# A change to a kernel

A Trainium2 kernel in raw Bass. Each change is traced through the code before it is run; then its result is given, and at the end why.

## The inputs

From the reference program:

~~~python
D_MODEL = 1024
BATCH = 1
SEQ = 256
DEPTH = 1
DEC_BATCH = 8
DEC_SEQ = 1
PAST_LEN = 2048
PAGE_SIZE = 128
HEAD_DIM = 64
N_HEADS = D_MODEL // HEAD_DIM
H_SB = N_HEADS // 2
H_DIL = N_HEADS - H_SB
D_SB = H_SB * HEAD_DIM
D_DIL = H_DIL * HEAD_DIM
ROT_DIM = HEAD_DIM // 4
ROPE_THETA = 500000.0
DILATED_PATTERNS = ((128, 1), (512, 4), (2048, 16))
WIN_MAX = max(w for w, _ in DILATED_PATTERNS)
Q_BLOCK = 128
SB_BIAS_INIT = -6.0
PEER_HEADS = 8
PEER_N_KEYS = 128
PEER_N_EXPERTS = PEER_N_KEYS * PEER_N_KEYS
PEER_D_KEY = 256
PEER_TOPK = 16
TOK_BLOCK = 128
NORM_EPS = 1e-6
kernel_name = "hymba_stickbreak_dilated_peer_step"
_drawn_inputs = setup_inputs
def setup_inputs(seed: int = 0) -> dict:
    key = jax.random.key(seed)
    ks = jax.random.split(key, 24)
    n_pages = PAST_LEN // PAGE_SIZE
    n_used = DEC_BATCH * n_pages
    n_phys = n_used + max(1, n_used // 4)
    buf = min(WIN_MAX, PAST_LEN)
    d_in = 3 * D_SB + 3 * D_DIL
    def nrm(k, shape, scale=1.0):
        return scale * jax.random.normal(k, shape, jnp.float32)
    page_table = jax.random.permutation(ks[0], n_phys)[:n_used].reshape(DEC_BATCH, n_pages).astype(jnp.int32)
    return {
        "x_prompt": nrm(ks[1], (BATCH, SEQ, D_MODEL)),
        "x_sample": nrm(ks[2], (DEC_BATCH, DEC_SEQ, D_MODEL)),
        "cache_sb_k": nrm(ks[3], (DEPTH, n_phys, PAGE_SIZE, H_SB, HEAD_DIM)),
        "cache_sb_v": nrm(ks[4], (DEPTH, n_phys, PAGE_SIZE, H_SB, HEAD_DIM)),
        "cache_dil_k": nrm(ks[5], (DEPTH, DEC_BATCH, buf, H_DIL, HEAD_DIM)),
        "cache_dil_v": nrm(ks[6], (DEPTH, DEC_BATCH, buf, H_DIL, HEAD_DIM)),
        "page_table": page_table,
        "c_prompt": nrm(ks[7], (BATCH, D_MODEL)),
        "c_sample": nrm(ks[8], (DEC_BATCH, D_MODEL)),
        "w_ada": nrm(ks[9], (DEPTH, D_MODEL, 6 * D_MODEL), 0.5 * D_MODEL ** -0.5),
        "b_ada": nrm(ks[10], (DEPTH, 6 * D_MODEL), 0.02),
        "norm_mix": 1.0 + nrm(ks[11], (DEPTH, D_MODEL), 0.02),
        "w_in": nrm(ks[12], (DEPTH, D_MODEL, d_in), D_MODEL ** -0.5),
        "sb_bias": SB_BIAS_INIT + nrm(ks[22], (DEPTH, H_SB), 0.1),
        "norm_out_sb": 1.0 + nrm(ks[13], (DEPTH, D_SB), 0.02),
        "norm_out_dil": 1.0 + nrm(ks[14], (DEPTH, D_DIL), 0.02),
        "w_out": nrm(ks[15], (DEPTH, D_MODEL, D_MODEL), D_MODEL ** -0.5),
        "norm_ffn": 1.0 + nrm(ks[16], (DEPTH, D_MODEL), 0.02),
        "w_peer_q": nrm(ks[17], (DEPTH, D_MODEL, PEER_HEADS * PEER_D_KEY), D_MODEL ** -0.5),
        "peer_sub_keys": nrm(ks[18], (DEPTH, PEER_HEADS, 2, PEER_N_KEYS, PEER_D_KEY // 2), (PEER_D_KEY // 2) ** -0.5),
        "peer_u": nrm(ks[19], (DEPTH, PEER_N_EXPERTS, D_MODEL), D_MODEL ** -0.5),
        "peer_v": nrm(ks[20], (DEPTH, PEER_N_EXPERTS, D_MODEL), PEER_HEADS ** -0.5),
        "norm_final": 1.0 + nrm(ks[21], (D_MODEL,), 0.02),
    }
def setup_inputs(seed=0):
    import zlib
    import numpy as np
    out = dict(_drawn_inputs(seed))
    spreads = {}
    factors = {'norm_mix': 2.949,
     'norm_out_sb': 8.0,
     'norm_out_dil': 8.0,
     'norm_ffn': 7.263,
     'norm_final': 2.753}
    for name, (base, spread) in spreads.items():
        noise = np.random.default_rng([zlib.crc32(name.encode()), seed]).standard_normal(out[name].shape)
        drawn = base * np.exp(spread * noise) if base else spread * noise
        out[name] = __import__('jax').numpy.asarray(drawn.astype(out[name].dtype))
    for name, factor in factors.items():
        out[name] = (out[name] * factor).astype(out[name].dtype)
    return out
~~~

## The kernel

This version passes the check below. Parts that the changes do not touch are left out, as marked.

~~~python
import itertools
from contextlib import ExitStack
import numpy as np
import concourse.bass as bass
from concourse import mybir
F32 = mybir.dt.float32
I32 = mybir.dt.int32
U32 = mybir.dt.uint32
ALU = mybir.AluOpType
ACT = mybir.ActivationFunctionType
AX = mybir.AxisListType.X
P = 128
D = 1024
KC = D // P
SEQ = 256
NB = 8
NTOK = SEQ + NB
HD = 64
NH = 8
DG = NH * HD
NPG = 16
PAST = NPG * P
WC = 256
WSLOTS = 4
ADA_CH, QKV_CH, OUT_CH, PQ_CH = 6 * D // WC, 6 * DG // WC, D // WC, 2 * D // WC
QA, KA, QB_, KB_, VA, VB_ = (DG * n for n in range(6))
ROUNDS = 3
CHUNKS = ADA_CH + QKV_CH + OUT_CH + PQ_CH
KVP = 2
# ... lines 30 to 35 stand in the diff
QUADS = P // QUAD
NSLOT = 8
RSLOTS = 10
VECTORS = 6
PROMPT = NB
MID, FAR = 96, 64
UNITS = 2 * NH + 1
PAIRS = NB * NH
HALF = 8
GATE1, SHIFT2, SCALE2, GATE2 = range(4)
LATE = 2
X4, NF4, NY4 = range(VECTORS, VECTORS + 3)
EPS = 1e-6
SCALE = HD ** -0.5
LOWEST = -3.0e38
MASKED = -1.0e30
_CONST = {}
_at = 0
for _name, _n in (("ident", P), ("tri", P), ("ones", P), ("later", P), ("cnt", 384), ("dbias", 384),
                  ("scnt", 384), ("sbias", 384), ("rope", 48), ("hmask", DG), ("unit8", 64), ("gfold", P), ("hfold", P), ("rep8", P), ("fold8", QUAD), ("iota", TOPK)):
    _CONST[_name] = (_at, _n)
    _at += _n
NCONST = _at
def constants():
    c = np.zeros((P, NCONST), np.float32)
    def put(name, a):
        at, n = _CONST[name]
        c[:a.shape[0], at:at + n] = a.reshape(a.shape[0], n)
    p, f = np.arange(P)[:, None], np.arange(P)[None, :]
    put("ident", (p == f).astype(np.float32))
    put("tri", (p >= f).astype(np.float32))
    put("ones", np.ones((P, P), np.float32))
    put("later", (p < f).astype(np.float32))
    def count(d):
        d = np.asarray(d)
        return sum(((d >= 0) & (d <= w) & (d % s == 0)).astype(np.float32) for w, s in ((128, 1), (512, 4), (2048, 16)))
    cnt = np.concatenate([count(p - f), count(P + p - f), count(p - f)], 1)
    put("cnt", cnt)
    put("dbias", np.where(cnt > 0, 0.0, MASKED).astype(np.float32))
    mid, far = 512 - 4 * np.arange(MID), 2048 - 16 * np.arange(P - MID + FAR)
    taps = np.concatenate([P - np.arange(P), mid, far, [0], np.full(P - FAR - 1, -1)])
    scnt = np.tile(count(taps), (NB * NH, 1))
    put("scnt", scnt)
    put("sbias", np.where(scnt > 0, 0.0, MASKED).astype(np.float32))
    inv = np.float32(500000.0) ** (-np.arange(8, dtype=np.float32) / np.float32(8))
    pos = np.concatenate([np.arange(SEQ), np.full(P, PAST)]).astype(np.float32)
    ang = (pos[:, None] * inv[None, :]).astype(np.float32)
    rope = np.concatenate([np.cos(ang), np.sin(ang)], 1).reshape(3, P, 16).transpose(1, 0, 2)
    put("rope", np.ascontiguousarray(rope).astype(np.float32))
    row = np.arange(P)[:, None] % QUAD
    put("hmask", (row == (np.arange(DG) // HD)[None, :]).astype(np.float32))
    put("unit8", np.tile(np.eye(8, dtype=np.float32).reshape(1, 64), (P, 1)))
# ... lines 88 to 94 left out
class Count:
    def __init__(self, sem, base=0):
        self.sem, self.base, self.n = sem, base, 0
    def inc(self, instruction):
        instruction.then_inc(self.sem, 1)
# ... lines 100 to 102 left out
    def wait(self, eng):
        eng.wait_ge(self.sem, self.value())
def build(nc, A):
    ctx = ExitStack()
    with ctx:
        def sb(name, shape, dt=F32):
            return ctx.enter_context(nc.sbuf_tensor(name, shape, dt))
        def sem(name):
            return ctx.enter_context(nc.semaphore(name))
# ... lines 112 to 136 left out
        msk = sb("msk", [P, DG])
# ... lines 138 to 150 left out
        gmix, gmerge, gcol = (gcols[:, n * KC:(n + 1) * KC] for n in range(3))
        bias_row = gcols[:, 3 * KC:3 * KC + 1]
        place = gcols[:, 3 * KC + 1:3 * KC + 2]
        zrow = diag[0:NB * NH, 0:3, :].rearrange("p g n -> p (g n)")
        QKV = Qf[:, 0:2 * 6 * DG].rearrange("p (t n) -> p t n", t=2)
        hT = HT[:, :].rearrange("p (c n) -> p c n", c=KC)
        Rf = R[:, :, :].rearrange("p s n -> p (s n)")
        W = [R[:, s, :].rearrange("p (c n) -> p c n", c=KC) for s in range(WSLOTS)]
        WA = [R[:, s, :].rearrange("p (c n) -> p c n", c=2) for s in range(WSLOTS)]
        KV = [Rf[:, at * 1024:(at + 1) * 1024].rearrange("p (g n) -> p g n", g=KVP) for at in (8, 9, 10, 11, 16, 17, 18, 19)]
        m_flat, h_flat = (a[:, :, :].rearrange("p s n -> p (s n)") for a in (m_all, H))
        DK = [a[:, s * 3 * DG:(s + 1) * 3 * DG].rearrange("p (g n) -> p g n", g=3) for a in (m_flat, h_flat) for s in range(2)]
        mskw = m_all[:, 3, 512:1024]
        VS = (4, 5, 8, 9)
        DV = [R[:, s, 0:3 * DG].rearrange("p (g n) -> p g n", g=3) for s in (6, 7)]
        subk = R[:, WSLOTS, :].rearrange("p (g n) -> p g n", g=16)
        QB = Rf[:, 6 * 2048:8 * 2048].rearrange("p (b n) -> p b n", b=NB)
        qz = Z[:, 0:2, :].rearrange("p s (c b n) -> p s c b n", c=4, b=NB)
        qz_flat = Z[:, 0:2, :].rearrange("p s (c n) -> p s c n", c=4)
        z1, zt, zl = Z[:, 0, :], Z[:, 1, :], Z[:, 2, :]
        def zq(a):
            return a.rearrange("p (m u n) -> p m u n", m=VQ, u=4)
        cwork = [Z[:, 2, (n + 2) * KC * QUAD:(n + 3) * KC * QUAD] for n in range(2)]
        mT = Z[:, 2, 0:4 * P].rearrange("p (v b n) -> p v b n", v=2, b=2)
        Hf = H[:, :, :].rearrange("p t n -> p (t n)")
        aw = [Hf[:, n * 768:(n + 1) * 768].rearrange("p (j n) -> p j n", j=2) for n in range(3)]
        stq, stk = (Qf[:, 12 * DG + n * 256:12 * DG + (n + 1) * 256].rearrange("p (t n) -> p t n", t=2) for n in range(2))
        qk = HT[:, 0:512]
        pT = HT[:, 512:1280].rearrange("p (j n) -> p j n", j=2)
        S = Qf[:, 0:UNITS * 2 * NKEY].rearrange("p (i c n) -> p i c n", i=UNITS, c=2)
        tw = Qf[:, UNITS * 2 * NKEY:UNITS * 2 * NKEY + 3072]
        eq = Z[:, 0, 0:2 * 512].rearrange("p (j n) -> p j n", j=2)
        eqz = Z[:, 1:3, :].rearrange("p a n -> p (a n)")
        eqz4 = eqz.rearrange("p (m g n) -> p g m n", g=2, n=PAIRS)
        def row_slot(k):
            return (5, 6, 7, 0, 1, 2, 3, 4)[k % NSLOT]
        sc, rep, cand, crep, oh, oh2 = (tw[:, n * 256:(n + 1) * 256] for n in range(6))
        tsm = tw[:, 1536:2048]
        tv = [tsm[:, 0:16], tsm[:, 16:32]]
        tif = [tsm[:, 32:48], tsm[:, 48:64]]
        cv, ctop_d, ctop_e = tsm[:, 64:80], tsm[:, 80:96], tsm[:, 96:112]
        eidf, row_f, col_f, e1f, e2f = (tsm[:, 112 + 16 * n:128 + 16 * n] for n in range(5))
        tst = tsm[:, 200:204]
        tiu = [sb("tiu0", [P, TOPK], U32), sb("tiu1", [P, TOPK], U32)]
        ciu = sb("ciu", [P, TOPK], U32)
        cint = sb("cint", [P, 2, TOPK], U32)
        ps = ctx.enter_context(nc.psum_tensor("ps", [P, 8, 512], F32))
        names = """ct_in id_in c_in x_in g_in small_in w_used ada_ev cs_ready xs_ready xs_mm pages_in xT_mm xT_ev
          mt_mm mt_ev hm_ready hs_ready qkv_mm ss_ready ss_mm out_mm f4_ready f4_mm m2_ready h_ssq h_rt
          h_ready hT_mm hT_ev qkv_ev qz_mm qz_ready zs_ev zT_mm k_used rot_done new_k new_v kv_out z_l z_abs
          z_suf z_s z_e zz_a dk_used qd_mm qd_ev dT_mm dm_ready de_ready dp_ready dU_mm pd_ev st_ready
          t_mm t_ev sc_mm s_l s_t s_L s_mm s_a s_e s_am o_mm o_ev d_zm d_e d_p d_tr d_pT d_o d_oe
# ... lines 203 to 209 stand in the diff
        v_ready = [sem(f"v_ready{n}") for n in range(VQ)]
        dk_ready = [sem(f"dk_ready{n}") for n in range(4)]
        dv_ready = [sem(f"dv_ready{n}") for n in range(2)]
        copied = [sem(f"copied{n}") for n in range(4)]
        e_ready = [sem(f"e_ready{n}") for n in range(NSLOT)]
        block = ctx.enter_context(nc.Block())
        wait_value = {eng: eng.alloc_register("wait_value") for eng in (nc.vector, nc.tensor, nc.gpsimd)}
        def wait_apart(eng, semaphore, value):
            if not isinstance(value, int):
                eng.reg_mov(wait_value[eng], value)
                value = wait_value[eng]
            eng.wait_ge(s["c_in"], 16)
            eng.wait_ge(semaphore, value)
        def window_rows(eng, to, b, slot, src, ready):
            rows = src[b:b + 1, :]
            eng.dma_start(to[slot][:, 0:2, :], rows[:, 0:2 * P * DG].rearrange("a (p g n) -> (a p) g n", g=2, n=DG)
                          ).then_inc(ready[slot], 16)
            eng.dma_start(to[slot][0:FAR, 2, :], rows[:, 2 * P * DG:].rearrange("a (p n) -> (a p) n", n=DG)).then_inc(ready[slot], 16)
        def window_end(eng, to, b, slot, new, ready):
            eng.dma_start(to[slot][FAR:FAR + 1, 2, :], new[b:b + 1, (PAST - 1) * DG:]).then_inc(ready[slot], 16)
        def new_rows(eng, name, r, out):
            for q in range(2):
                at = (PAST - 1) * DG + q * WC
                eng.dma_start(A[name][:, at:at + WC], s4[(2 + q) * QUAD:(2 + q) * QUAD + NB, r, :]).then_inc(out, 16)
        def page_chunk(eng, b, c, cache, ready, waits):
            for sm, v in waits:
                eng.wait_ge(sm, v)
            for g in range(KVP):
                page = eng.value_load(pages[0:1, bass.ds(b * NPG + c * KVP + g, 1)], min_val=0, max_val=cache.shape[0] - 1)
                eng.dma_start(KV[c % KVS][:, g, :],
                              cache[bass.ds(page, 1)].rearrange("a p n -> (a p) n")).then_inc(ready[c % KVS], 16)
        def key_pages(eng, b, chunks, first=False):
            for c in chunks:
                page_chunk(eng, b, c, A["sb_k"], kv_ready, [] if first else [(s["k_used"], b * CPB + (c - CPB + 1))])
        def value_quad(b, m):
            nc.gpsimd.indirect_dma_start(
# ... lines 246 to 251 stand in the diff
            sp.dma_start(cT[:, :, :], A["cT"].rearrange("p (c n) -> p c n", c=KC)).then_inc(s["ct_in"], 16)
            sp.dma_start(ident, A["consts"][:, 0:P]).then_inc(s["id_in"], 16)
            for t in range(2):
                sp.dma_start(x[:, t, :], A["x"][t * P:(t + 1) * P, :]).then_inc(s["x_in"], 16)
            sp.dma_start(G[:, :, :], A["grp"].rearrange("p (v n) -> p v n", n=WC)).then_inc(s["g_in"], 16)
            sp.dma_start(gcols[:, :], A["gcols"]).then_inc(s["small_in"], 16)
            sp.dma_start(sbb[:, :], A["sb_bias"].to_broadcast([P, NH])).then_inc(s["small_in"], 16)
            sp.dma_start(pages[:, :], A["pages"]).then_inc(s["pages_in"], 16)
# ... lines 260 to 306 stand in the diff
                for t in range(2):
                    sp.dma_start(A[name + "_p"][t * P:(t + 1) * P, :], QKV[:, t, col:col + DG]).then_inc(s["kv_out"], 16)
            for name, r, k in (("sb_k_n", 0, 2), ("sb_v_n", 2, 0)):
                for q in range(2):
                    sp.dma_start(A[name][:, q * WC:(q + 1) * WC],
                                 s4[(k + q) * QUAD:(k + q) * QUAD + NB, r, :]).then_inc(s["kv_out"], 16)
            sp.wait_ge(s["new_v"], 32)
# ... lines 314 to 329 stand in the diff
                sp.wait_ge(s["y_ready"], t + 1)
                sp.dma_start(A["y_p"][t * P:(t + 1) * P, :], H[:, t, :]).then_inc(s["y_out"], 16)
            sp.wait_ge(s["y_ready"], 3)
            for k in range(QUADS):
                sp.dma_start(A["y_s"][:, k * WC:(k + 1) * WC], H4[k * QUAD:k * QUAD + NB, :]).then_inc(s["y_out"], 16)
            sp.wait_ge(s["kv_out"], 16 * 12)
# ... lines 336 to 342 stand in the diff
            for k in range(WSLOTS):
                pool.dma_start(R[:, k, :], A["wts"][k]).then_inc(w_ready[k], 16)
            def weight_rounds(first, end):
                with pool.Fori(first, end) as r:
                    for k in range(WSLOTS):
                        pool.wait_ge(s["w_used"], r * WSLOTS + (k - WSLOTS + 1))
                        pool.dma_start(R[:, k, :], A["wts"][bass.ds(r * WSLOTS + k, 1)].rearrange("a p n -> (a p) n")
                                       ).then_inc(w_ready[k], 16)
            def weight(r, k):
                pool.wait_ge(s["w_used"], r * WSLOTS + (k - WSLOTS + 1))
                pool.dma_start(R[:, k, :], A["wts"][r * WSLOTS + k]).then_inc(w_ready[k], 16)
            weight_rounds(1, 2)
            pool.wait_ge(s["pages_in"], 32)
            key_pages(pool, 0, ODD, first=True)
            weight_rounds(2, 4)
            weight(4, 0)
            weight(4, 1)
            for b in range(1, NB):
                key_pages(pool, b, ODD)
                if b < NB - 1:
                    weight((b + 17) // WSLOTS, (b + 17) % WSLOTS)
            pool.wait_ge(s["qkv_ev"], 15)
            new_rows(pool, "dil_v_s", 2, s["new_v"])
            pool.wait_ge(s["rows_ready"], 1)
            for m in range(VQ):
                pool.wait_ge(s["k_used"], (NB - 1) * CPB + 2 * m + 2)
                value_quad(0, m)
            weight_rounds(6, 7)
            for b in range(1, NB):
                for m in range(VQ):
                    pool.wait_ge(s["v_used"], (b - 1) * VQ + m + 1)
                    value_quad(b, m)
# ... lines 375 to 380 stand in the diff
                pool.tensor_copy(idst[:, par, :], idx[:, bass.ds(i, 1), :].rearrange("p a n -> p (a n)")
                                 ).then_inc(s["id_st"], 1)
                wait_apart(pool, s["id_st"], i + 1)
                for k in range(TOPK):
                    if first and row_slot(k) < WSLOTS:
                        pool.wait_ge(s["w_used"], CHUNKS - WSLOTS + row_slot(k) + 1)
                    elif first and row_slot(k) == WSLOTS:
                        pool.wait_ge(s["score_mm"], UNITS)
                    if not (first and k < NSLOT):
                        wait_apart(pool, s["e_used"], i * TOPK + (k - NSLOT + 1))
                    pool.indirect_dma_start(
                        out=R[:, row_slot(k), :], out_offset=None, in_=A["uv"],
                        in_offset=bass.IndirectOffsetOnAxis(ap=idst[:, par, k:k + 1], axis=0),
                    ).then_inc(e_ready[k % NSLOT], 16)
            head_rows(0, 0, True)
            head_rows(1, 1, False)
            with pool.Fori(1, NH) as i:
                head_rows(i * 2, 0, False)
                head_rows(i * 2 + 1, 1, False)
            pool.wait_ge(s["idec_ready"], 1)
            for k in range(HALF):
                pool.wait_ge(s["e_used"], (UNITS - 1) * TOPK + (k - NSLOT + 1))
                pool.indirect_dma_start(
                    out=R[:, row_slot(k), :], out_offset=None, in_=A["uv"],
                    in_offset=bass.IndirectOffsetOnAxis(ap=idec[:, k:k + 1], axis=0),
                ).then_inc(e_ready[k % NSLOT], 16)
        @block.tensor
        def _(pe):
            def w_round(r, k):
                pe.wait_ge(w_ready[k], r * 16 + 16)
            pe.wait_ge(s["cs_ready"], 1)
            def ada_slots(r, first, bank, slots):
                for k in slots:
                    w_round(r + first, k)
                    for c in range(2):
                        for q in range(QUADS):
                            last = pe.matmul(ps[q * QUAD:(q + 1) * QUAD, bank, 0:WC], cT[:, 2 * k + c, :],
                                             WA[k][:, c, q * WC:(q + 1) * WC], start=(k + c == 0), stop=(2 * k + c == KC - 1))
                    last.then_inc(s["w_used"], 1)
            def spread(vector, half, bank, mm):
                for j in range(2):
                    row = (2 * half + j) * QUAD + PROMPT
                    last = pe.matmul(ps[:, bank, j * WC:(j + 1) * WC], ident[:, row:row + 1].to_broadcast([P, P]),
                                     mq[:, vector, :], start=True, stop=True)
                last.then_inc(mm, 1)
            def turn_prompt(t, banks, mm):
                for half, bank in enumerate(banks):
                    for c in range(4):
                        last = pe.transpose(ps[:, bank, c * P:(c + 1) * P],
                                            H[:, t, (4 * half + c) * P:(4 * half + c + 1) * P], ident)
                    last.then_inc(mm, 1)
# ... lines 432 to 449 left out
            pe.wait_ge(s["h_ready"], 3)
# ... lines 451 to 495 left out
            def keys_and_queries(b, queries):
                for n, _ in enumerate(keys(b)):
                    if n < len(queries):
# ... lines 499 to 501 left out
                        else:
                            pe.wait_ge(s["rot_done"], 6)
# ... lines 504 to 540 left out
            def sticks_values(g):
# ... lines 542 to 544 left out
                for j in range(2):
                    o0, o1 = ps[:, 5, j * HD:(j + 1) * HD], ps[:, 5, P + j * HD:P + (j + 1) * HD]
                    v = [QKV[:, t, bass.ds(VA + j * HD + g * P, HD)] for t in range(2)]
# ... lines 548 to 577 left out
            for n in range(NPG // 2):
                last = pe.transpose(ps[:, 6 + n // 4, n % 4 * P:(n % 4 + 1) * P], zl[:, bass.ds(n // 4 * 512 + n % 4, P, step=4)], ident)
            last.then_inc(s["zT_mm"], 1)
            turn_pair(2)
            pe.wait_ge(s["dk_used"], NB)
# ... lines 583 to 592 left out
            def add_rows(base, sel, mask, first, rows):
                for q in range(2):
                    g = slice((base + q) * QUAD, (base + q + 1) * QUAD)
                    last = pe.matmul(ps[g, 3, 0:WC], sel[0:rows, :], mask[0:rows, q * WC:(q + 1) * WC], start=first, stop=True,
# ... lines 597 to 600 left out
            def pages_pv(i, half):
                if half == 0:
                    pe.wait_ge(s["ast_ready"], i + 1)
                for m in range(half * 2, half * 2 + 2):
                    pe.wait_ge(v_ready[m], i * 16 + 16)
                    for u in range(4):
                        last = pe.matmul(quad(0, u), ast[:, i % 2, 4 * m + u, :], R[:, VS[m], u * DG:(u + 1) * DG],
# ... lines 608 to 640 left out
            def dilated_values(g, first=False):
                pe.wait_ge(s["d_pT"], g + 1)
                if not first:
                    pe.wait_ge(s["d_oe"], g)
                for j in range(2):
                    o0, o1 = ps[:, 5, j * HD:(j + 1) * HD], ps[:, 5, P + j * HD:P + (j + 1) * HD]
                    v = [QKV[:, t, bass.ds(VB_ + j * HD + g * P, HD)] for t in range(2)]
# ... lines 648 to 681 left out
            dilated_values(0, first=True)
# ... lines 683 to 746 left out
            pe.wait_ge(s["h_ready"], 4)
# ... lines 748 to 751 left out
            pe.wait_ge(s["h_ready"], 5)
            turn_group(H4[:, :], 7, 0, s["hT_mm"])
            pe.wait_ge(s["h_ready"], 6)
# ... lines 755 to 758 left out
            def query_group(r, k, j, first):
# ... lines 760 to 762 left out
                if not (first and 2 * k + j < 2):
# ... lines 764 to 768 left out
            def score_group(r, k, j, first):
                m = r * 8 + (2 * k + j)
                pe.wait_ge(s["pq_ev"], m + 1)
                if not (first and 2 * k + j < 2):
                    pe.wait_ge(s["score_ev"], m - 1)
                for t in range(2):
                    last = pe.matmul(ps[:, 2 + j, t * P:(t + 1) * P], eq[:, j, t * P:(t + 1) * P],
                                     subk[:, bass.ds(m, 1), :].rearrange("p a n -> p (a n)"), start=True, stop=True)
                last.then_inc(s["score_mm"], 1)
            def pq_round(r, first):
                for k in range(WSLOTS):
                    for j in range(2):
                        query_group(r, k, j, first)
                    for j in range(2):
                        score_group(r, k, j, first)
            pq_round(0, True)
            with pe.Fori(1, 2) as r:
# ... lines 786 to 799 left out
            def experts(t, banks):
# ... lines 801 to 803 left out
                with pe.Fori(0, NH) as h:
# ... lines 805 to 812 left out
            pe.wait_ge(s["z_v"], 1)
# ... lines 814 to 817 left out
            for k in range(HALF):
                pe.wait_ge(s["diag_done"], (UNITS - 1) * TOPK + k + 1)
                for q in range(QUADS):
                    last = pe.matmul(ps[q * QUAD:(q + 1) * QUAD, 0, 0:WC], diag[:, k % 4, 0:QUAD],
                                     R[:, row_slot(k), D + q * WC:D + (q + 1) * WC],
                                     start=(k == 0), stop=(k == HALF - 1))
                last.then_inc(s["e_used"], 1)
            pe.wait_ge(s["f4_ready"], 1)
            pe.matmul(ps[:, 1, 0:1], cst("gfold"), stat[:, 18:19], start=True, stop=True).then_inc(s["f4_mm"], 1)
        @block.scalar
        def _(act):
            act.wait_ge(s["ct_in"], 16)
            act.activation(cwork[0], cT[:, :, :].rearrange("p c n -> p (c n)"), ACT.Exp, scale=-1.0).then_inc(s["act"], 1)
            act.wait_ge(s["h_ssq"], 1)
            act.activation(stat[:, 4:7], stat[:, 0:3], ACT.Sqrt).then_inc(s["h_rt"], 1)
            def half_turned(t, half, bank, ev):
                act.activation(hT[:, 4 * half:4 * half + 4, t * P:(t + 1) * P],
                               ps[:, bank, :].rearrange("p (c n) -> p c n", c=4), ACT.Copy).then_inc(ev, 1)
            for n in range(4):
                act.wait_ge(s["xT_mm"], n + 1)
                half_turned(n // 2, n % 2, 4 + n, s["xT_ev"])
            def spread_ev(slot, half, n):
                act.wait_ge(s["bc2_mm"], n + 1)
                act.activation(m_all[:, slot, half * 512:(half + 1) * 512], ps[:, 4, :], ACT.Copy).then_inc(s["bc2_ev"], 1)
            def qkv_ev(r):
                for n in range(4):
                    t, half = divmod(n, 2)
                    act.wait_ge(s["qkv_mm"], r * 4 + n + 1)
                    at = r * D + half * 512
                    act.activation(QKV[:, t, at:at + 512], ps[:, n, :], ACT.Copy).then_inc(s["qkv_ev"], 1)
                act.wait_ge(s["w_used"], 2 * WSLOTS + (r + 1) * WSLOTS)
                act.activation(s4[:, r, :], ps[:, 4, 0:WC], ACT.Copy).then_inc(s["qkv_ev"], 1)
            qkv_ev(0)
            def queries_ev(mm, ev, first, banks):
                for b in range(NB):
                    act.wait_ge(mm, b + 1)
                    act.activation(QB[:, b, :], ps[:, first + b % banks, :], ACT.Copy).then_inc(ev, 1)
            qkv_ev(1)
            def stage_pair(g, colq, colk):
                act.activation(stq, QKV[:, 0:2, bass.ds(colq + g * P, P)], ACT.Copy)
                act.activation(stk, QKV[:, 0:2, bass.ds(colk + g * P, P)], ACT.Copy).then_inc(s["st_ready"], 1)
            def turned_pair(i):
                act.wait_ge(s["t_mm"], i + 1)
                act.activation(qk, ps[:, 0, :], ACT.Copy).then_inc(s["t_ev"], 1)
            def sticks_logs(g):
                act.wait_ge(s["s_l"], g * 2 + 2)
                st = Count(s["s_t"], g * 3)
                st.inc(act.activation(aw[1], aw[0], ACT.Abs))
                st.wait(act)
                st.inc(act.activation(aw[1], aw[1], ACT.Exp, scale=-1.0))
                st.wait(act)
                st.inc(act.activation(aw[1], aw[1], ACT.Ln, bias=1.0))
# ... lines 870 to 881 stand in the diff
            sticks_logs(1)
            turned_pair(2)
            stage_pair(3, QA, KA)
            act.wait_ge(s["z_l"], 1)
            steps = Count(s["z_abs"])
            steps.inc(act.activation(zt, z1, ACT.Abs))
            steps.wait(act)
            steps.inc(act.activation(zt, zt, ACT.Exp, scale=-1.0))
            steps.wait(act)
            steps.inc(act.activation(zt, zt, ACT.Ln, bias=1.0))
            sticks_exp(1)
            act.wait_ge(s["dm_ready"], 1)
            act.activation(zrow[:, :], zrow[:, :], ACT.Exp, bias=stat[0:64, 9:10], scale=SCALE).then_inc(s["de_ready"], 1)
            sticks_logs(2)
            act.wait_ge(s["z_e"], 1)
            act.activation(z1, z1, ACT.Exp).then_inc(s["zz_a"], 1)
            def stage_b(i, to, sel, rows, ready):
                act.activation(to[:, 0:rows.shape[1], 0:NH], rows, ACT.Copy)
                act.activation(sel[:, 0:NB], cst("unit8")[:, i * NB:(i + 1) * NB], ACT.Copy).then_inc(ready, 1)
            def page_stage(i):
                if i >= 2:
                    act.wait_ge(s["oA_mm"], i - 1)
                rows = Z[:, 0, :].rearrange("p (g n) -> p g n", g=NPG)[:, :, bass.ds(i, NH, step=NB)]
                stage_b(i, ast[:, i % 2, :, :], selst[:, i % 2, :], rows, s["ast_ready"])
            def window_stage(i):
                if i:
                    act.wait_ge(s["oB_mm"], i)
                stage_b(i, wst, selw, pd[:, :, i * NH:(i + 1) * NH], s["pdst_ready"])
            def dilated_exp(g):
                act.wait_ge(s["d_zm"], g + 1)
                for j in range(2):
                    for n, c in enumerate((slice(0, 128), slice(128, 384))):
                        last = act.activation(aw[0][:, j, c], aw[0][:, j, c], ACT.Exp,
                                              bias=stat[:, 20 + 2 * j + n:21 + 2 * j + n], scale=SCALE)
                last.then_inc(s["d_e"], 1)
            def dilated_turned(g):
                act.wait_ge(s["d_tr"], g + 1)
                act.activation(pT, ps[:, 1:3, 0:384], ACT.Copy).then_inc(s["d_pT"], 1)
            def late_spread_ev(n):
                spread_ev(n // 2, n % 2, n)
            act.wait_ge(s["zz_a"], 1)
            page_stage(0)
            page_stage(1)
            turned_pair(3)
            act.wait_ge(s["rot_done"], 6)
            stage_pair(0, QB_, KB_)
            sticks_exp(2)
            sticks_logs(3)
            act.wait_ge(s["dU_mm"], 1)
            act.activation(pd[:, :, :], ps[:, 3, 0:192].rearrange("p (g n) -> p g n", g=3), ACT.Copy).then_inc(s["pd_ev"], 1)
            act.wait_ge(s["pd_ev"], 1)
# ... lines 933 to 960 left out
            act.wait_ge(s["dk_used"], NB)
# ... lines 962 to 982 left out
            for b in range(2):
                last = act.activation(hT[:, bass.ds(b, QUADS, step=2), SEQ:NTOK],
# ... lines 985 to 989 left out
            def pq_ev(r, k, first):
                for j in range(2):
# ... lines 992 to 996 left out
                    if not (first and k == 0):
# ... lines 998 to 1002 left out
                for j in range(2):
# ... lines 1004 to 1006 left out
                    act.activation(S[:, bass.ds(h, 2, step=NH), j, :],
                                   ps[:, 2 + j, 0:256].rearrange("p (t n) -> p t n", t=2), ACT.Copy
                                   ).then_inc(s["score_ev"], 1)
            def top_exp(i):
                act.wait_ge(s["topsm"], i + 1)
                act.activation(ctop_e, ctop_d, ACT.Exp).then_inc(s["tope"], 1)
            act.wait_ge(s["z_v"], 1)
# ... lines 1014 to 1029 left out
            def weights(i, decode):
# ... lines 1031 to 1034 left out
                else:
                    act.activation(gst[:, :], gall[:, bass.ds(i, 1), :].rearrange("p a n -> p (a n)"), ACT.Copy
# ... lines 1037 to 1052 left out
            def head_weights(i, first=False, top=None, decode=False):
                for k in weights(i, decode):
                    if not (first and k < 4):
# ... lines 1056 to 1065 left out
            head_weights(0, first=True, top=2)
            with act.Fori(1, NH) as h:
                head_weights(h, top=h + 2)
            final_root(0)
            with act.Fori(0, NH - 1) as h:
# ... lines 1071 to 1075 left out
        def _(dve):
# ... lines 1077 to 1091 left out
            def ada_rows(v, bank, chunks_used):
                dve.wait_ge(s["w_used"], chunks_used)
                mv = mq[:, bass.ds(v, 1), :].rearrange("p a n -> p (a n)")
# ... lines 1095 to 1115 left out
            for t in range(2):
                dve.tensor_scalar(H[:, t, :], x[:, t, :], stat[:, t:t + 1], None, ALU.mult).then_inc(s["h_ready"], 1)
            dve.tensor_scalar(H4[:, :], x4, stat[:, 2:3], None, ALU.mult).then_inc(s["h_ready"], 1)
# ... lines 1119 to 1145 left out
            for half in range(2):
                for j in range(2):
                    f = slice(j * HD, (j + 1) * HD)
                    for b in range(2):
                        last = dve.tensor_copy(
                            qz_flat[f, half, bass.ds(b, 2, step=2), bass.ds(half * 2 * NB + j * NB, NB, step=QUAD + 1)],
# ... lines 1152 to 1160 left out
            for t in range(3):
                heads = 2 * NH if t < 2 else WC // HD
                qkr = (QKV[:, t, QB_:QB_ + 2 * DG] if t < 2 else s4[:, 1, :]).rearrange("p (h d) -> p h d", d=HD)
# ... lines 1164 to 1170 left out
                dve.tensor_tensor(x1, rot[0], rot[1], ALU.subtract).then_inc(s["rot_done"], 1)
                dve.tensor_tensor(x2, rot[2], rot[3], ALU.add).then_inc(s["rot_done"], 1)
            def window_scores(b):
                slot = b if b < 4 else b % 2
                dve.wait_ge(s["qd_ev"], b + 1)
                dve.wait_ge(dk_ready[slot], 48 * (1 + (b >= 4) + (b >= 6)))
                kv = DK[slot]
                kc = Count(s["dst"], b)
                kc.inc(dve.tensor_tensor(kv, kv, QB[:, b:b + 1, :].to_broadcast([P, 3, DG]), ALU.mult))
                kc.wait(dve)
                dve.tensor_reduce(zd[:, :, b * NH:(b + 1) * NH],
                                  kv.rearrange("p g (h d) -> p g h d", h=NH), AX, ALU.add).then_inc(s["dk_used"], 1)
            def both(a):
                return a.rearrange("p j (n k) -> p j n k", n=3)[:, :, bass.ds(0, 2, step=2), :]
# ... lines 1185 to 1280 left out
            def dilated_out(g):
                dve.wait_ge(s["dis"], g * 3 + 3)
                dve.wait_ge(s["d_o"], g + 1)
                for j in range(2):
                    for t in range(2):
                        last = dve.tensor_scalar(QKV[:, t, bass.ds(QB_ + j * HD + g * P, HD)],
# ... lines 1287 to 1348 left out
            def group_sums(t):
                for q, col in groups:
                    o = QKV[:, t, col:col + DG]
                    last = dve.tensor_tensor_reduce(H[:, t, q * DG:(q + 1) * DG], o, o, 1.0, 0.0, ALU.mult, ALU.add,
                                                    stat[:, 10 + 2 * t + q:11 + 2 * t + q])
                return last
            def group_scale(t):
                for q, col in groups:
                    last = dve.tensor_scalar(H[:, t, q * DG:(q + 1) * DG], QKV[:, t, col:col + DG],
# ... lines 1358 to 1362 left out
            dve.tensor_scalar(stat[:, 10:14], stat[:, 10:14], 1.0 / DG, EPS, ALU.mult, ALU.add).then_inc(s["ff_ready"], 1)
# ... lines 1364 to 1381 left out
            dve.wait_ge(s["new_k"], 32)
            dve.wait_ge(s["new_v"], 32)
            dve.memset(eqz, 0.0)
            dve.memset(tw[:, 2048:2048 + P], 0.0).then_inc(s["z_v"], 1)
            dve.wait_ge(s["ss_mm"], 1)
            mean(stat[:, 15:16], ps[:, 7, 0:1], DG).then_inc(s["ff_ready"], 1)
# ... lines 1388 to 1397 left out
            def modulate(t):
                step(dve.reciprocal(stat[:, t:t + 1], stat[:, t + 4:t + 5]))
                step(dve.scalar_tensor_tensor(H[:, t, :], x[:, t, :], stat[:, t:t + 1], m_all[:, SCALE2, :], ALU.mult, ALU.mult))
                dve.tensor_tensor(H[:, t, :], H[:, t, :], m_all[:, SHIFT2, :], ALU.add).then_inc(s["h_ready"], 1)
# ... lines 1402 to 1428 left out
            dve.tensor_tensor(H4[:, :], H4[:, :], mq[:, LATE + SHIFT2, :], ALU.add).then_inc(s["h_ready"], 1)
            dve.wait_ge(s["h_rt"], 4)
            modulate(1)
            def top16(tk, vals, where, row, spare):
                wait_apart(dve, tk.sem, tk.value())
                tk.inc(dve.max(vals[:, 0:8], row))
                wait_apart(dve, tk.sem, tk.value())
                dve.max_index(where[:, 0:8], vals[:, 0:8], row)
                tk.inc(dve.match_replace(spare, vals[:, 0:8], row, LOWEST))
                wait_apart(dve, tk.sem, tk.value())
                tk.inc(dve.max(vals[:, 8:16], spare))
                wait_apart(dve, tk.sem, tk.value())
# ... lines 1441 to 1448 left out
            def choose(i, scores=UNITS):
                dve.wait_ge(s["score_ev"], scores)
                tk = Count(s["tks"], i * TOPSTEPS)
                tk.inc(dve.tensor_copy(sc, S[:, bass.ds(i, 1), :, :].rearrange("p a c n -> p (a c n)")))
# ... lines 1453 to 1463 left out
                dve.tensor_scalar(ctop_d, cv, cv[:, 0:1], None, ALU.subtract).then_inc(s["topsm"], 1)
# ... lines 1465 to 1484 left out
                dve.tensor_copy(idx[:, bass.ds(i, 1), :].rearrange("p a n -> p (a n)"), eidf)
                dve.wait_ge(s["tope"], i + 1)
# ... lines 1487 to 1490 left out
                dve.tensor_scalar(gall[:, bass.ds(i, 1), :].rearrange("p a n -> p (a n)"), ctop_e, tst[:, 1:2], None,
# ... lines 1492 to 1502 left out
            def finish(t, bank, acc, value, gate):
                n = P
                dve.wait_ge(acc, value)
                dve.wait_ge(s["fin_in"], 16)
# ... lines 1507 to 1524 left out
            with dve.Fori(0, NH) as h:
                dot_rows(h, 0, beside=choose(h + 2))
            all_of(finish(0, 4, s["e_used"], NH * TOPK, m_all[:, GATE2, :]))
            with dve.Fori(0, NH - 1) as h:
# ... lines 1529 to 1546 left out
_OUTS = [("y_p", (SEQ, D), (1, SEQ, D)), ("y_s", (NB, D), (NB, 1, D)),
         ("sb_k_p", (SEQ, DG), (1, 1, SEQ, NH, HD)), ("sb_v_p", (SEQ, DG), (1, 1, SEQ, NH, HD)),
         ("dil_k_p", (SEQ, DG), (1, 1, SEQ, NH, HD)), ("dil_v_p", (SEQ, DG), (1, 1, SEQ, NH, HD)),
         ("sb_k_n", (NB, DG), (1, NB, 1, NH, HD)), ("sb_v_n", (NB, DG), (1, NB, 1, NH, HD)),
         ("dil_k_s", (NB, PAST * DG), (1, NB, PAST, NH, HD)), ("dil_v_s", (NB, PAST * DG), (1, NB, PAST, NH, HD))]
def kernel(**inputs):
# ... lines 1553 to 1562 left out
    def head_pairs(pages):
        return pages.reshape(-1, P, 4, P).transpose(0, 3, 2, 1).reshape(-1, P, DG)
    bias_rows = np.broadcast_to(a["sb_bias"].reshape(4, 1, 2, 1), (4, 2, 2, NB)).reshape(P, 1)
    w_in = a["w_in"][0].reshape(D, 6, DG)[:, (0, 1, 3, 4, 2, 5), :].reshape(D, 6 * DG)
# ... lines 1567 to 1575 left out
    def windows(cache):
        rows = cache[0].reshape(NB, PAST, DG)
        near = np.concatenate([rows[:, PAST - P:], rows[:, PAST - 512:PAST - P:4], rows[:, 0:512:16]], 1)
        near = near.reshape(NB, 2, P, DG).transpose(0, 2, 1, 3).reshape(NB, 2 * P * DG)
        return np.concatenate([near, rows[:, 512:512 + 16 * FAR:16].reshape(NB, FAR * DG)], 1)
    arrays = {
# ... lines 1582 to 1596 left out
        "dil_k": a["cache_dil_k"].reshape(NB, PAST * DG),
        "dil_v": a["cache_dil_v"].reshape(NB, PAST * DG),
        "win_k": windows(a["cache_dil_k"]),
# ... lines 1600 to 1604 left out
    A = {k: nc.dram_tensor("in_" + k, v.shape, mybir.dt.from_np(v.dtype), kind="ExternalInput").ap()
         for k, v in arrays.items()}
    for name, shape, _ in _OUTS:
        A[name] = nc.dram_tensor("out_" + name, shape, F32, kind="ExternalOutput").ap()
    build(nc, A)
    r = _run(nc, [{"in_" + k: v for k, v in arrays.items()}], core_ids=[0])
    return tuple(r.results[0]["out_" + name].reshape(final) for name, _, final in _OUTS)
~~~

## The check

Each version is built for the chip and then run in the instruction-level simulator with its race detector on. The run must end, and the outputs must be finite and agree with the reference within bounds. A version can fail by a data race, a semaphore race, a deadlock, NaN or inf, wrong values, a read of memory that it has not written, or a refusal by the build. The simulator fills memory that was never written with NaN and refuses most reads of bytes that still belong to an earlier tile.

## Change 1, to the kernel above

~~~diff
--- before.py
+++ after.py
@@ -30,6 +30,8 @@
 KVS = 8
 CPB = NPG // KVP
 VQ = NPG // 4
+COPIES = 8 * NB
+EARLY, POOL_FROM, POOL_COPIES, SP_AHEAD = 16, 26, 10, 8
 TOPK = 16
 NKEY = 128
 QUAD = 32
@@ -203,7 +205,7 @@
           ast_ready v_used msk_ready oA_mm vd_used pdst_ready mskd_ready oB_mm mg_ready mg_mm mg_ev out_ev
           bc2_mm bc2_ev pq_mm pq_ev score_mm score_ev top_done rows_ready id_st g_st dot_done gel_done w_done
           diag_done e_used ff_ready f_rt y_ready y_out hr_mm hr_ev idec_ready dve act dst dis tks subk_in
-          z_v topsm tope fin_in""".split()
+          z_v topsm tope fin_in copied_pool""".split()
         s = {n: sem(n) for n in names}
         w_ready = [sem(f"w_ready{n}") for n in range(WSLOTS)]
         kv_ready = [sem(f"kv_ready{n}") for n in range(KVS)]
@@ -246,6 +248,12 @@
                 out=R[:, VS[m], :], out_offset=None, in_=A["sb_v"],
                 in_offset=bass.IndirectOffsetOnAxis(ap=vrow[:, b * VQ + m:b * VQ + m + 1], axis=0),
             ).then_inc(v_ready[m], 16)
+        def copy_piece(eng, n):
+            b, q, m = n // 8, n % 8 // 2, n % 2
+            src, dst = ((A["dil_k"], A["dil_k_s"]), (A["dil_v"], A["dil_v_s"]))[m]
+            size = (PAST - 1) * DG // 4
+            return eng.dma_start(dst[b:b + 1, q * size:(q + 1) * size].rearrange("a (r n) -> (a r) n", r=P),
+                                 src[b:b + 1, q * size + DG:(q + 1) * size + DG].rearrange("a (r n) -> (a r) n", r=P))
         EVEN, ODD = range(0, CPB, 2), range(1, CPB, 2)
         @block.sync
         def _(sp):
@@ -260,47 +268,17 @@
             sp.dma_start(vrow[:, :], A["vrow"]).then_inc(s["pages_in"], 16)
             sp.dma_start(const[:, P:], A["consts"][:, P:]).then_inc(s["c_in"], 16)
             sp.wait_ge(s["pages_in"], 32)
-            def copy_piece(pair, odd, m, q):
-                src, dst = ((A["dil_k"], A["dil_k_s"]), (A["dil_v"], A["dil_v_s"]))[m]
-                n = (PAST - 1) * DG // 4
-                landed = copied[2 * odd + m]
-                if not (isinstance(pair, int) and isinstance(q, int) and pair + q == 0):
-                    sp.wait_ge(landed, pair * 64 + q * 16)
-                sp.dma_start(dst[bass.ds(pair * 2 + odd, 1), bass.ds(q * n, n)].rearrange("a (r n) -> (a r) n", r=P),
-                             src[bass.ds(pair * 2 + odd, 1), bass.ds(q * n + DG, n)].rearrange("a (r n) -> (a r) n", r=P)
-                             ).then_inc(landed, 16)
-            def copy_windows(pair, odd, quarters=range(4)):
-                for q in quarters:
-                    for m in range(2):
-                        copy_piece(pair, odd, m, q)
+            def copies(first, end):
+                for n in range(first, end):
+                    landed = copied[n % 4]
+                    if n >= SP_AHEAD:
+                        sp.wait_ge(landed, 16 * ((n - SP_AHEAD) // 4 + 1))
+                    copy_piece(sp, n if n < POOL_FROM else n + POOL_COPIES).then_inc(landed, 16)
             sp.wait_ge(s["w_used"], 4)
             key_pages(sp, 0, EVEN, first=True)
-            for odd in range(2):
-                copy_windows(0, odd)
-            with sp.Fori(1, 4) as b:
+            copies(0, EARLY)
+            with sp.Fori(1, NB) as b:
                 key_pages(sp, b, EVEN)
-            sp.wait_ge(s["h_ready"], 3)
-            for b in range(2):
-                window_rows(sp, DK, b, b, A["win_k"], dk_ready)
-            key_pages(sp, 4, EVEN)
-            sp.wait_ge(s["rot_done"], 6)
-            new_rows(sp, "dil_k_s", 1, s["new_k"])
-            for b in range(2, 4):
-                window_rows(sp, DK, b, b, A["win_k"], dk_ready)
-            key_pages(sp, 5, EVEN)
-            sp.wait_ge(s["new_k"], 32)
-            for b in range(4):
-                window_end(sp, DK, b, b, A["dil_k_s"], dk_ready)
-            key_pages(sp, 6, EVEN)
-            def more_keys(b):
-                sp.wait_ge(s["dk_used"], b - 3 if b < 6 else b - 1)
-                window_rows(sp, DK, b, b % 2, A["win_k"], dk_ready)
-                window_end(sp, DK, b, b % 2, A["dil_k_s"], dk_ready)
-            for b in range(4, 6):
-                more_keys(b)
-            key_pages(sp, 7, EVEN)
-            for b in range(6, NB):
-                more_keys(b)
             sp.wait_ge(s["qkv_ev"], 5 * ROUNDS)
             sp.wait_ge(s["rot_done"], 6)
             for name, col in (("sb_k", KA), ("sb_v", VA), ("dil_k", KB_), ("dil_v", VB_)):
@@ -314,16 +292,14 @@
             sp.wait_ge(s["dk_used"], NB)
             for b in range(NB):
                 if b == 2:
-                    copy_windows(1, 0, range(2))
+                    copies(EARLY, POOL_FROM)
                 if b >= 2:
                     sp.wait_ge(s["vd_used"], b - 1)
                 window_rows(sp, DV, b, b % 2, A["win_v"], dv_ready)
                 window_end(sp, DV, b, b % 2, A["dil_v_s"], dv_ready)
             sp.wait_ge(s["v_used"], (NB - 1) * VQ + 1)
             sp.dma_start(subk, A["subk"].rearrange("p (g n) -> p g n", g=16)).then_inc(s["subk_in"], 16)
-            copy_windows(1, 0, range(2, 4))
-            for pair, odd in ((1, 1), (2, 0), (2, 1), (3, 0), (3, 1)):
-                copy_windows(pair, odd)
+            copies(POOL_FROM, COPIES - POOL_COPIES)
             sp.wait_ge(s["h_ready"], 6)
             sp.dma_start(m_all[:, SHIFT2, :], A["norm_final"].to_broadcast([P, D])).then_inc(s["fin_in"], 16)
             for t in range(2):
@@ -336,7 +312,8 @@
             sp.wait_ge(s["new_k"], 32)
             sp.wait_ge(s["new_v"], 32)
             for n in range(4):
-                sp.wait_ge(copied[n], 16 * 4 * NB // 2)
+                sp.wait_ge(copied[n], 16 * len(range(n, COPIES - POOL_COPIES, 4)))
+            sp.wait_ge(s["copied_pool"], 16 * POOL_COPIES)
             sp.wait_ge(s["y_out"], 16 * (2 + QUADS))
         @block.gpsimd
         def _(pool):
@@ -375,6 +352,8 @@
                 if b in (1, 2, 5):
                     for k in range(WSLOTS):
                         weight(9 if b == 5 else 6 + b, k)
+            for n in range(POOL_FROM, POOL_FROM + POOL_COPIES):
+                copy_piece(pool, n).then_inc(s["copied_pool"], 16)
             weight_rounds(10, CHUNKS // WSLOTS)
             def head_rows(i, par, first):
                 pool.wait_ge(s["top_done"], i + 1)
@@ -870,12 +849,30 @@
             def sticks_exp(g):
                 act.wait_ge(s["s_a"], g * 2 + 2)
                 act.activation(aw[2], aw[2], ACT.Exp).then_inc(s["s_e"], 1)
+            def more_keys(b):
+                act.wait_ge(s["dk_used"], b - 3 if b < 6 else b - 1)
+                window_rows(act, DK, b, b % 2, A["win_k"], dk_ready)
+                window_end(act, DK, b, b % 2, A["dil_k_s"], dk_ready)
+            act.wait_ge(s["h_ready"], 3)
+            for b in range(2):
+                window_rows(act, DK, b, b, A["win_k"], dk_ready)
+            act.wait_ge(s["rot_done"], 6)
+            new_rows(act, "dil_k_s", 1, s["new_k"])
+            for b in range(2, 4):
+                window_rows(act, DK, b, b, A["win_k"], dk_ready)
             queries_ev(s["qd_mm"], s["qd_ev"], 5, 1)
+            act.wait_ge(s["new_k"], 32)
+            for b in range(4):
+                window_end(act, DK, b, b, A["dil_k_s"], dk_ready)
             stage_pair(0, QA, KA)
             qkv_ev(2)
+            for b in range(4, 6):
+                more_keys(b)
             turned_pair(0)
             stage_pair(1, QA, KA)
             sticks_logs(0)
+            for b in range(6, NB):
+                more_keys(b)
             turned_pair(1)
             stage_pair(2, QA, KA)
             sticks_exp(0)
~~~

### Trace

1. The diff, hunk by hunk.
 - Constants `COPIES` = 64, `EARLY` 16, `POOL_FROM` 26, `POOL_COPIES` 10, `SP_AHEAD` 8.
 - A new semaphore `copied_pool`.
 - `copy_piece(eng, n)` becomes shared and static; it touches `dil_k`, `dil_v`, `dil_k_s` and `dil_v_s` in DRAM.
 - The SP block: `copies` on `copied[n % 4]`, and key pages in `sp.Fori(1, NB)`; the window loads and `new_rows` of the keys leave.
 - SP later: `copies(16, 26)` and `copies(26, 54)`; the closing waits change.
 - Pool: ten copies on `copied_pool`.
 - ACT: window loads into `DK`, `new_rows`, `window_end`, `more_keys`; semaphores `dk_ready`, `new_k`, `dk_used`.

2. Coverage of the copies. SP takes n = 0..53, mapped to 0..25 and then to 36..63 by `n + POOL_COPIES`. Pool takes 26..35. Together that is 64 distinct pieces. For n = 63, b = 7, q = 3, m = 1. `size` = 2047·512/4 = 262016, and each of 128 rows has 2047 elements. The last source slice ends at 4·262016 + 512 = 1048576, which is PAST·DG. Nothing runs out of bounds. The destination ends at 2047·512, so it is disjoint from the last row that `new_rows` writes at `(PAST - 1) * DG`.

3. Closing counts. `len(range(n, 54, 4))` is 14, 14, 13, 13, total 54. Pool's ten give 160, matching `16 * POOL_COPIES`. The totals can be reached and leave nothing outstanding.

4. The throttle inside `copies`: "sp.wait_ge(landed, 16 * ((n - SP_AHEAD) // 4 + 1))" with `landed = copied[n % 4]`. By hand: n = 0..7 have no wait, so 0 and 4 both go out on `copied[0]`. At n = 8 the wait is `copied[0] >= 16`. Two DMAs that each add 16 may be in flight on it. Question: does the value 16 identify copy 0? The Trainium skill on DMA says up to 16 SDMA engines each post a +1 as they finish, that completion is not FIFO per issuing engine, and that a wait on a semaphore shared by two DMAs in flight can be met by the later one's early increments. It asks for one semaphore per in-flight slot. So copy 4's engines can fill part of the 16.

5. A middle trip and the last: n = 16 waits `copied[0] >= 48` with 0, 4, 8 and 12 issued. Copy 8 was issued only after a count of 16 and copy 12 only after 32, so the value 48 may be made with part of 12. At n = 53 the wait is `copied[1] >= 16·12` = 192, while 13 copies (1, 5, ..., 49) have been issued, worth 208. No wait on the total 208 comes before the issue. The old code waited `landed, pair * 64 + q * 16`, exactly the sum of all previous copies on that semaphore, so only one was in flight there. The new form differs in precisely this. Is there another line that orders copy 0 against copy 4? Between them SP issues only copies 1..3, without a wait; after `copies(0, EARLY)` the next SP waits are on `k_used`. No line closes it.

6. Does the ambiguous wait harm data? The copies write disjoint DRAM, and the wait only limits depth; the final waits use full totals. So values stay right, and the fault is in the wait itself: different increments can meet it, which the check names as a failure.

7. Removed SP waits and ACT's replacements. ACT waits `h_ready` 3 before `DK` 0 and 1, then `rot_done` 6, issues `new_rows`, and waits `new_k` 32 before `window_end`. `new_rows` puts two DMAs of 16 on `new_k`, so 32 is the full total. `dk_ready[slot]` collects 16·3 = 48 per window, and `window_scores` waits 48, 96, 144, always the full total issued on that slot.

8. Slot reuse in `more_keys`. b = 4 waits `dk_used` 1 (slot 0 freed by window 0), b = 5 waits 2, b = 6 waits 5 (window 4 scored), b = 7 waits 6. Each overwrite of `DK[b % 2]` follows its reader. `DK[2]` and `DK[3]` lie in `H`; ACT first waits `xT_mm` up to 4 and `rot_done`, at least as much as SP waited for.

9. Could ACT stop for ever? `rot_done` 6 needs `qkv_ev(0)` and `qkv_ev(1)`, both earlier on ACT. For `more_keys(4)`, `dk_used` 1 needs `qd_ev` 1 and `dk_ready[0]` 48; both come from earlier ACT instructions. `more_keys(6)` needs windows 0 to 4 scored before ACT reaches `sticks_logs(1)`. Where DVE calls `window_scores` is left out, so a cycle through stick-breaking steps can be neither shown nor excluded.

10. SP's `Fori(1, 8)`: `key_pages` waits `k_used >= b·8 + c - 7`; for b = 1, c = 0 that is 1, and for b = 7, c = 6 it is 55. `k_used` comes from PE, and the issue order of the pages is kept. The loop form already existed for b = 1..3. SP no longer stands behind window waits here, which only loosens it.

11. Pool's ten copies carry no wait among themselves, and `copied_pool` is waited on only at its full 160, which is unambiguous. HBM-to-HBM DMA from Pool, SP or ACT is ordinary.

12. Weighing. Values, bounds and space show no fault. The throttle at n = 8, `copied[0] >= 16` with copies 0 and 4 both able to add to it, is met early on every schedule and has no closing line. It is expected to be reported as a semaphore race before the less certain ACT cycle of step 9 could matter. The remaining chance of passing rests on the detector treating one queue's completions as ordered, which the skill's account of completion does not support.

Verdict before the run: it fails with a semaphore race (chance of passing: 24 in 100).

### Result

The version failed with a semaphore race.

~~~text
SemaphoreRace: SP (I-185) waits for semaphore $242 copied0 >= 16, which can be met by SP (I-176) (incremented it to 16) and also by SP (I-180) (incremented it to 32): on hardware the wait may pass after either.
~~~

## Trying a fix

Step 4 found it. I-185 is the copy n = 8 waiting for `copied0` at 16; I-176 and I-180 are copies 0 and 4. `SP_AHEAD` must equal the four `copied` semaphores, leaving one copy in flight on each and curing every later throttle wait without more semaphores.

~~~diff
--- before.py
+++ after.py
@@ -32,5 +32,5 @@
 VQ = NPG // 4
 COPIES = 8 * NB
-EARLY, POOL_FROM, POOL_COPIES, SP_AHEAD = 16, 26, 10, 8
+EARLY, POOL_FROM, POOL_COPIES, SP_AHEAD = 16, 26, 10, 4
 TOPK = 16
 NKEY = 128
~~~

For n from 4 to 53 the wait is now 16 * (n // 4), the full sum already issued on `copied[n % 4]`; n = 53 waits for 208. Copies depend only on earlier DMA completions there, and the closing totals are unchanged, so no new cycle appears. The remaining risk is one that the first fault hid: ACT waits in `more_keys`, while left-out DVE lines decide when windows are scored. Chance of passing: 77 in 100.

The patched version passed the check.

The run confirms the cure: every throttle wait now asks for the full sum issued on its semaphore, though the patched version was not run on a chip. "`SP_AHEAD` must equal the four `copied` semaphores" holds only for four semaphores: six, indexed by `n % 6`, would keep six copies in flight if each wait asked for the full sum issued on its semaphore. The patch gives up depth, at most four of SP's copies in flight instead of eight. The forecast's ACT risk rested on left-out DVE lines.

## Why change 1 failed

The rule is the Trainium skill's, on DMA: completion is not FIFO per issuing engine, so each in-flight slot needs its own semaphore. A shared one is safe only if every increment that a wait does not count is ordered after that wait or after the increments it counts; here copy 4 was issued before the wait and nothing ordered it after copy 0's completion. The kernel before obeyed the rule with `pair * 64 + q * 16`, the full total issued on that semaphore before each new piece.

On a chip only pacing would suffer: the pieces write disjoint DRAM and the closing waits demand full totals. No chip run is shown.

The trace in hindsight. The trace's forecast was right. Steps 4 and 5 decided it, and the numbers in them recount correctly. One statement is false. Step 8 says ACT waits "at least as much as SP waited for", but the old SP had also passed `key_pages(sp, 4, EVEN)`, hence `k_used` up to 4·8 + 6 − 7 = 31, before loading `DK[2]` and `DK[3]`; ACT has no such wait. Step 9 rested on left-out DVE lines. The patched version keeps those ACT loads unchanged and passed, so in the simulator neither dropping that wait nor the cycle doubted in step 9 caused a failure.

To carry over. When a DMA throttle is deepened from one to several in flight, check at every wait that its value equals the full total issued so far on that semaphore, or that every increment beyond that value is ordered after the increments it counts. Otherwise give each in-flight slot its own semaphore.
